# A change to a kernel

A Trainium2 kernel in Tile. Each change is traced through the code before it is run; then its result is given, and at the end why.

## The inputs

From the reference program:

~~~python
D_MODEL = 1024
BATCH = 1
SEQ = 256
DEPTH = 1
CHUNK = 64
Q_BLOCK = 128
POOL_WINDOWS = (2, 4, 8, 16)
N_POOL_GROUPS = len(POOL_WINDOWS)
POOL_GROUP_DIM = D_MODEL // 8
POOL_DIM = N_POOL_GROUPS * POOL_GROUP_DIM
N_HEADS = 8
HEAD_DIM = D_MODEL // 16
V_HEAD_DIM = 2 * HEAD_DIM
QK_DIM = N_HEADS * 2 * HEAD_DIM
V_DIM = N_HEADS * V_HEAD_DIM
IN_DIM = POOL_DIM + 2 * QK_DIM + V_DIM
D_FF = 4 * D_MODEL
N_BRANCHES = 2
EPS = 1e-6
GRID_W = 64
CTX_LEN = 256
MLA_HEADS = 8
MLA_NOPE = 64
MLA_ROPE = 32
MLA_QK = MLA_NOPE + MLA_ROPE
MLA_V = 64
Q_LORA = 384
KV_LORA = 256
NA_HEADS = 8
NA_DIM = 64
NA_WIN_H = 8
NA_WIN_W = 16
MIX_WIDTH = MLA_HEADS * MLA_V + NA_HEADS * NA_DIM
Q_COLS = Q_LORA + NA_HEADS * NA_DIM
KV_COLS = KV_LORA + MLA_ROPE + 2 * NA_HEADS * NA_DIM
N_GROUPS = 4
EXPERTS_PER_GROUP = 4
N_EXPERTS = N_GROUPS * EXPERTS_PER_GROUP
TOP_K_IN_GROUP = 2
D_EXPERT = 512
ROPE_THETA = 10000.0
NORM_EPS = 1e-6
MASK_VALUE = -1e30
_drawn_inputs = setup_inputs
def setup_inputs(seed=0):
    out = dict(first_inputs(seed))
    for name, value in second_inputs(seed + 1).items():
        if name != "x":
            out[name + "_2"] = value
    return out
def setup_inputs(seed=0):
    import zlib
    import numpy as np
    out = dict(_drawn_inputs(seed))
    spreads = {}
    factors = {'b_gate': 8.0,
     'ctx_2': 3.628,
     'b_mod_2': 5.407,
     'norm_attn_g_2': 8.0,
     'norm_ffn_g_2': 8.0,
     'q_a_norm_g_2': 8.0,
     'kv_a_norm_g_2': 8.0,
     'w_uq_2': 4.327,
     'na_rel_bias_2': 8.0,
     'b_router_group_2': 8.0,
     'b_router_expert_2': 31.8,
     'final_norm_g_2': 9.056}
    for name, (base, spread) in spreads.items():
        noise = np.random.default_rng([zlib.crc32(name.encode()), seed]).standard_normal(out[name].shape)
        drawn = base * np.exp(spread * noise) if base else spread * noise
        out[name] = __import__('jax').numpy.asarray(drawn.astype(out[name].dtype))
    for name, factor in factors.items():
        out[name] = (out[name] * factor).astype(out[name].dtype)
    return out
~~~

## The kernel

This version passes the check below. Parts that the changes do not touch are left out, as marked.

~~~python
import numpy as np
from contextlib import ExitStack, contextmanager
import concourse.bass as bass
import concourse.tile as tile
from concourse import bacc, mybir
from concourse._compat import with_exitstack
from concourse.bass_utils import run_bass_kernel_spmd
from concourse.masks import make_identity
F32 = mybir.dt.float32
F32R = mybir.dt.float32r
I32 = mybir.dt.int32
AF = mybir.ActivationFunctionType
OP = mybir.AluOpType
AX = mybir.AxisListType
PSUM = bass.MemoryType.PSUM
D = 1024
T = 256
H = 8
EPS = 1e-6
NEG = -1e30
LAMBDA_INIT = 0.2
SLOPES = [2.0 ** (-8.0 * (i + 1) / 8) for i in range(8)]
C_GMIX, C_BGATE, C_PSCALE, C_GFFN, C_GQ, C_GK, C_GSUB = 0, 8, 24, 28, 36, 37, 38
C_GATT, C_QA, C_KVA, C_C, C_CC = 39, 47, 50, 52, 60
C_BSH, C_BSC = 68, 76
NCOL = 84
FAR = 4096.0
CAP = 128.0
AHEAD_LOAD = 0
LAT_SFREE = 4.0
LAT_SQ = 2.2
LAT_RSTD = 4.5
LAT_K = 4.5
LAT_POOL = 4.5
LAT_NORM = 6.0
LAT_SM = 9.0
LAT_SPLIT = 3.0
# ... lines 38 to 43 left out
AHEAD_SPLIT = 300
CHAIN = 300
MM = 0.328
MODP = 0
MIXP = 1000
HEADP = 300
PREK = 1
PREO = 1
ACC2 = (0, 1, 5, 7)
TPB = ((4, 5), (4, 5), (4, 4), (4, 3))
MODW = 512
NAVB = 0
ROUTE = 3000
ROT = (None, 7, 12, 9, None, None, None, 0, 6, 3)
FFN_MOD = dict(enumerate(((0,), (1,), (16,), (2,), (3,), (17,), (4,), (5,), (18,), (6,), (7,), (19,), (20,), (21,), (22,), (23,))))
class Jobs:
    def __init__(self):
        self.clock = 0.0
        self.jobs = []
    def add(self, rank, gen):
        self.jobs.append([rank, self.clock, None, gen])
    def run(self):
        while self.jobs:
            ready = [j for j in self.jobs if j[1] <= self.clock and (j[2] is None or j[2]())]
            if not ready:
                self.clock = min(j[1] for j in self.jobs if j[1] > self.clock)
                continue
            job = min(ready, key=lambda j: j[0])
            try:
                step = next(job[3])
            except StopIteration:
                self.jobs.remove(job)
                continue
            cost, wait, cond = (step + (None,))[:3] if isinstance(step, tuple) else (step, 0.0, None)
            self.clock += cost
            job[1], job[2] = self.clock + wait, cond
@with_exitstack
def tile_two_blocks(ctx, tc, a, dbg=None, upto=99):
    nc = tc.nc
    consts = ctx.enter_context(tc.tile_pool(name="consts", bufs=1))
    act = ctx.enter_context(tc.tile_pool(name="act", bufs=1))
    wraw = ctx.enter_context(tc.tile_pool(name="wraw", bufs=4))
    whl = ctx.enter_context(tc.tile_pool(name="whl", bufs=4))
    wk = ctx.enter_context(tc.tile_pool(name="wk", bufs=2))
    dram = ctx.enter_context(tc.tile_pool(name="dram", bufs=1, space=bass.MemoryType.DRAM))
    pp = ctx.enter_context(tc.tile_pool(name="pp", bufs=1, space=PSUM))
    def big(slot, shape, dt, name):
        return act.tile(shape, dt, name=name, tag=f"B{slot}")
    def bank(i, name, dt=F32):
        return pp.tile([128, 512], dt, name=name, tag=f"P{i}")
    mm_i = [0]
    mm_banks = [(0, 1, 2)]
    def mmbank(name):
        b = mm_banks[0]
        mm_i[0] += 1
        return bank(b[mm_i[0] % len(b)], name)
    def dump(name, ap):
        if dbg is not None and name in dbg:
            nc.sync.dma_start(dbg[name], ap.bitcast(F32) if ap.dtype == F32R else ap)
    table = {"load": None, "uses": []}
    def order(later, earlier):
        tc.add_manual_dep(later, earlier.name, mybir.DependencyInfo(mybir.DependencyClass.NoSync,
                                                                    mybir.DependencyReason.DATA), reason="table order")
    def lut(*args, **kw):
        i = nc.scalar.activation(*args, **kw).ins
        if table["load"] is not None:
            order(i, table["load"])
        table["uses"].append(i)
        return i
    def use_table(name):
        i = nc.scalar.preload_act_table_set(name).ins
        for u in table["uses"]:
            order(i, u)
        table["load"] = i
        table["uses"] = []
    matmul, transpose = nc.tensor.matmul, nc.tensor.transpose
    def load(ap, shape=(128, 2048), slot=None):
        if slot is None:
            w = wraw.tile(list(shape), F32, name="w", tag="w")
        else:
            w = big(slot, list(shape), F32, "w")
        with tc.high_priority(offset=AHEAD_LOAD):
            nc.sync.dma_start(w, ap)
        return w
    early = []
    def split(src, n, after=None):
        hi = whl.tile([128, 1024], F32R, name="whi", tag="whi")[:, :n]
        lo = whl.tile([128, 1024], F32R, name="wlo", tag="wlo")[:, :n]
        with tc.high_priority(offset=AHEAD_SPLIT):
            i = nc.scalar.copy(hi, src).ins, nc.vector.tensor_sub(lo, src, hi).ins
            early[:] = [*early, *i][-4:]
        if after is not None:
            for n in range(2):
                order(i[n], after[n])
        return hi, lo
    def split_block(w, after=None):
        parts = [split(w[:, i * 1024:(i + 1) * 1024], 1024, after) for i in range(2)]
        def at(idx, width):
            o = idx * width
            g, r = divmod(o, 1024)
            return parts[g][0][:, r:r + width], parts[g][1][:, r:r + width]
        return at
    def mm3(out, w, x, start, stop):
        i = matmul(out, w[0], x[0], start=start, stop=False).ins
        matmul(out, w[0], x[1], start=False, stop=False)
        matmul(out, w[1], x[0], start=False, stop=stop)
        return i
    def dense_pair(wsrc, xs, name, kt=8, pb=None, raw=None):
        w = split_block(load(wsrc) if raw is None else raw)
        ps = (pb or mmbank(name))
        for m in range(2):
            for k in range(kt):
                hi, lo = w(k, 256)
                mm3(ps[:, m * 256:(m + 1) * 256], (hi[:, m * 128:(m + 1) * 128], lo[:, m * 128:(m + 1) * 128]),
                    (xs[0][:, k, :], xs[1][:, k, :]), k == 0, k == kt - 1)
        return ps
    def dense_steps(ps, w, xs, groups=(range(8),), width=256):
        n = 0
        for g in groups:
            for m in range(2):
                for k in g:
                    hi, lo = w(k, width)
                    o = ps[:, m * 256:(m + 1) * 256]
                    x = xs[0][:, k, :], xs[1][:, k, :]
                    c = slice(m * 128, (m + 1) * 128)
                    last = g is groups[-1] and k == g[-1]
                    matmul(o, hi[:, c], x[0], start=n == 0, stop=False, skip_group_check=True)
                    matmul(o, hi[:, c], x[1], start=False, stop=False, skip_group_check=True)
                    matmul(o, lo[:, c], x[0], start=False, stop=last, skip_group_check=True)
                    n += 1
                    yield MM
    use_table("silu_and_others")
    cols = consts.tile([128, NCOL], F32, name="cols")
    nc.sync.dma_start(cols, a["cols"])
    cs = consts.tile([128, 16], F32, name="cs")
    lut(cs, cols[:, C_C:C_C + 16], AF.Silu)
    use_table("natural_log_exp_and_others")
    xT = big(0, [128, 8, T], F32, "xT")
    first = wraw.tile([128, 2048], F32, name="w", tag="w")
    nc.sync.dma_start(xT[:, 0:2, :], a["xT"][:, 0:2, :])
    nc.sync.dma_start(first[:, 0:1024], a["w_in"][0][:, 0:1024])
    nc.sync.dma_start(xT[:, 2:4, :], a["xT"][:, 2:4, :])
    nc.sync.dma_start(xT[:, 4:6, :], a["xT"][:, 4:6, :])
    nc.sync.dma_start(first[:, 1024:2048], a["w_in"][0][:, 1024:2048])
    nc.sync.dma_start(xT[:, 6:8, :], a["xT"][:, 6:8, :])
    meanD = consts.tile([128, 1], F32, name="meanD")
    nc.gpsimd.memset(meanD, 1.0 / 1024)
    mean256 = consts.tile([128, 1], F32, name="mean256")
    nc.gpsimd.memset(mean256, 1.0 / 256)
    mean384 = consts.tile([128, 1], F32, name="mean384")
    nc.gpsimd.memset(mean384, 1.0 / 384)
    onesf = wk.tile([128, 128], F32, name="onesf", tag="nt", bufs=1)
    nc.gpsimd.memset(onesf, 1.0)
    ones_r = consts.tile([128, 128], F32R, name="ones_r")
    nc.vector.tensor_copy(ones_r, onesf)
    ones = ones_r.bitcast(F32)
    mean64 = consts.tile([128, 2], F32, name="mean64")
    nc.gpsimd.memset(mean64, 0.0)
    nc.gpsimd.memset(mean64[0:64, 0:1], 1.0 / 64)
    nc.gpsimd.memset(mean64[64:128, 1:2], 1.0 / 64)
    ident = consts.tile([128, 128], F32, name="ident")
    make_identity(nc, ident)
    dist = consts.tile([128, 384], F32, name="dist", tag="cA")
    pfix = consts.tile([128, 4, 16], F32, name="pfix", tag="cC")
    lam4 = consts.tile([128, 4], F32, name="lam4")
    neglam = lam4[:, 3:4]
    gq8 = consts.tile([128, 2], F32, name="gq8")
    def col(i, n=1):
        return cols[:, i:i + n]
    def small_inputs():
        nc.sync.dma_start(pfix, a["pfix"])
        nc.sync.dma_start(dist, a["dist"])
        lq = wk.tile([128, 256], F32, name="lq", tag="nt", bufs=1)
        nc.sync.dma_start(lq, a["lambda_qk"].to_broadcast([128, 256]))
        lscr = wk.tile([128, 64], F32, name="lscr", tag="am")
        nc.vector.tensor_tensor_reduce(out=lscr, in0=lq[:, 0:64], in1=lq[:, 64:128], scale=1.0, scalar=0.0,
# ... lines 220 to 222 left out
        lame = consts.tile([128, 2], F32, name="lame")
        lut(lame, lam4[:, 0:2], AF.Exp)
        nc.vector.tensor_sub(lam4[:, 2:3], lame[:, 1:2], lame[:, 0:1])
        nc.vector.tensor_scalar(lam4[:, 3:4], lam4[:, 2:3], -LAMBDA_INIT, None, op0=OP.add)
        nc.vector.tensor_scalar(gq8[:, 0:1], col(C_GQ), 0.125, None, op0=OP.mult)
        nc.vector.tensor_scalar(gq8[:, 1:2], col(C_GSUB), 1.0 - LAMBDA_INIT, None, op0=OP.mult)
    def scaled_split(hi, lo, src, gain):
        nc.scalar.activation(hi, src, AF.Copy, scale=gain)
        nc.vector.scalar_tensor_tensor(lo, src, gain, hi, op0=OP.mult, op1=OP.subtract)
    def copy_split(hi, lo, src):
        nc.scalar.copy(hi, src)
        nc.vector.tensor_sub(lo, src, hi)
    def small(n, name, bufs=2):
        return wk.tile([128, n], F32, name=name, tag=name, bufs=bufs)
    def rstd(out, v, n):
        y = small(16, "ry")[:, :n]
        t = small(16, "rt")[:, :n]
        lut(y, v, AF.Ln)
        e = lut(y, y, AF.Exp, scale=-0.5)
        nc.vector.tensor_mul(t, y, y)
        nc.vector.scalar_tensor_tensor(t, v, -0.5, t, op0=OP.mult, op1=OP.mult)
        nc.vector.scalar_tensor_tensor(out, t, 1.5, y, op0=OP.add, op1=OP.mult)
        return e
    def rstd_dve(out, v, n):
        y = small(4, "dy")[:, :n]
        t = small(4, "dt")[:, :n]
        nc.vector.tensor_scalar(y.bitcast(I32), v.bitcast(I32), 1, None, op0=OP.logical_shift_right)
        nc.vector.tensor_scalar(y.bitcast(I32), y.bitcast(I32), -1, 0x5f3759df, op0=OP.mult, op1=OP.add)
        for i in range(3):
            nc.vector.tensor_mul(t, y, y)
            nc.vector.scalar_tensor_tensor(t, v, -0.5, t, op0=OP.mult, op1=OP.mult)
            nc.vector.scalar_tensor_tensor(out if i == 2 else y, t, 1.5, y, op0=OP.add, op1=OP.mult)
    def squares(src):
        acc = None
        for p in range(4):
            sq = wk.tile([128, 2, T], F32, name="sq", tag="sq")
            nc.scalar.activation(sq, src[:, 2 * p:2 * p + 2, :], AF.Square)
            if acc is None:
                acc = wk.tile([128, T], F32, name="sqa", tag="ny")
                nc.vector.tensor_add(acc, sq[:, 0, :], sq[:, 1, :])
            else:
                nc.vector.tensor_add(sq[:, 0, :], sq[:, 0, :], sq[:, 1, :])
                nc.vector.tensor_add(acc, acc, sq[:, 0, :])
        return acc
    def mean_mm(ps, acc):
        for tb in range(2):
            matmul(ps[:, tb:tb + 1], acc[:, tb * 128:(tb + 1) * 128], meanD, start=True, stop=True)
    def rows_of_cols(ps, c):
        for tb in range(2):
            matmul(ps[:, tb * 128:(tb + 1) * 128], c[:, tb:tb + 1].to_broadcast([128, 128]), ident,
                             start=True, stop=True)
    macc = {}
    MOD_SLOT = {0: 5, 1: 6, 4: 7, 5: 8}
    @contextmanager
    def low_priority(n):
        p = tc.cur_priority
        tc.cur_priority = p + n
        yield
        tc.cur_priority = p + (tc.cur_priority - p - n)
# ... lines 282 to 302 left out
    def mod_sums(j):
# ... lines 304 to 320 left out
        parts = []
        for hf in range(2):
            f = slice(hf * 512, hf * 512 + 512)
            hi = wk.tile([128, 512], F32R, name="mhi", tag="ah")
            lo = wk.tile([128, 512], F32R, name="mlo", tag="al")
            copy_split(hi, lo, macc[j][:, f])
            parts.append((hi, lo))
        yield
        for hf in range(2):
            f = slice(hf * 512, hf * 512 + 512)
            ps = bank(7, "mod")
            matmul(ps, ones_r, parts[hf][0], start=True, stop=False)
            matmul(ps, ones_r, parts[hf][1], start=False, stop=True)
            if j == 4:
                nc.vector.scalar_tensor_tensor(a2row[:, f], ps, 1.0, a2row[:, f], op0=OP.add, op1=OP.mult)
            else:
                nc.scalar.copy(g2row[:, f], ps)
        yield
        if j == 4:
# ... lines 340 to 342 left out
            nc.vector.tensor_copy(a2col, ps[:, 0:8])
    xh = big(1, [128, 8, T], F32R, "xh")
    xl = big(2, [128, 8, T], F32R, "xl")
    for k in range(8):
        scaled_split(xh[:, k, :], xl[:, k, :], xT[:, k, :], col(C_GMIX + k))
    xs = (xh, xl)
    slot12 = big(12, [128, 2560], F32, "macc")
    kxb = slot12[:, 1024:1536]
    mse = consts.tile([128, 2], F32, name="mse")
    epsq = consts.tile([128, 2], F32, name="epsq")
    rcol = consts.tile([128, 2], F32, name="rcol")
    rb = consts.tile([128, T], F32, name="rb", tag="cB")
# ... lines 355 to 364 left out
    J = Jobs()
    done = set()
    ups = []
    def when(*names):
        return lambda: all(n in done for n in names)
    def stats():
        acc = squares(xT)
        yield 0, 9.0
        ms = bank(7, "ms")
        mean_mm(ms, acc)
        nc.vector.tensor_scalar(mse, ms[:, :2], EPS, None, op0=OP.add)
        nc.vector.tensor_scalar(epsq, mse, EPS, None, op0=OP.mult)
        rstd(rcol, mse, 2)
        yield 0.43, 2.0
        rb_ps = bank(7, "rb_ps")
        rows_of_cols(rb_ps, rcol)
        nc.vector.tensor_copy(rb, rb_ps[:, :T])
        small_inputs()
        yield 0.86, 0.5, when("u")
        for b in range(2):
            nc.vector.tensor_mul(upad[:, 2 * b:2 * b + 2, 16:], ups[b].rearrange("p (m t) -> p m t", m=2),
                                 rb.unsqueeze(1).to_broadcast([128, 2, T]))
        wg = big(11, [128, 2, 512], F32R, "wg")
        wgh, wgl = wg[:, 0], wg[:, 1]
        copy_split(wgh, wgl, load(a["w_grp"], (128, 512)))
        for g in range(4):
            yield 0, LAT_POOL
            pool_group(g, wgh, wgl)
            yield 0.35
    def pool_group(g, wgh, wgl):
# ... lines 395 to 397 left out
        while sh < w:
            nxt = wk.tile([128, 16 + T], F32, name="win", tag="sb0")
# ... lines 400 to 404 left out
        mixed = wk.tile([128, T], F32, name="pmix", tag="am")
        nc.vector.scalar_tensor_tensor(mixed, cur[:, 16:], 1.0 / w, upad[:, g, 16:], op0=OP.mult,
                                       op1=OP.subtract)
        mh = wk.tile([128, T], F32R, name="pmh", tag="ah")
        ml = wk.tile([128, T], F32R, name="pml", tag="al")
# ... lines 410 to 415 left out
        ps = mmbank("v")
# ... lines 417 to 427 left out
    def gate_block(g):
        half, j = divmod(g, 4)
        if gates[half] is None:
            gates[half] = big(10 + half, [128, 8, T], F32, "gate")
        ps = mmbank("gate")
        yield from dense_steps(ps, split_block(load(a["w_gate"][g])), xs)
        nc.vector.tensor_mul(gates[half][:, 2 * j:2 * j + 2, :], ps.rearrange("p (m t) -> p m t", m=2),
                             rb.unsqueeze(1).to_broadcast([128, 2, T]))
    pair = {}
    def qk_block(p, n):
        if n == 0:
            pair[p] = {"qk": big(5 + p % 2, [128, 4, 512], F32R, "qk"), "st": bank(7, "st"), "heads": 0}
        s = pair[p]
        w = split_block(load(a["w_in"][(2, 6)[n] + p]))
        ps = mmbank("q") if n == 0 else bank(2, "k")
        yield from dense_steps(ps, w, xs)
        sq = wk.tile([128, 512], F32, name="sq", tag="sq")
        nc.scalar.activation(sq, ps, AF.Square)
        if n == 0:
            scaled_split(s["qk"][:, 0, :], s["qk"][:, 1, :], ps, gq8[:, 0:1])
        J.add(1, qk_stats(p, n, sq, ps))
    def qk_stats(p, n, sq, ps):
# ... lines 450 to 470 left out
        kn = wk.tile([128, 512], F32, name="kn", tag="ny")
        nc.vector.scalar_tensor_tensor(kn, ps, col(C_GK), kxb, op0=OP.mult, op1=OP.mult)
# ... lines 473 to 476 left out
    PARTS = ((0, 128), (128, 256))
    s_free = [0.0]
    def head_lane(j):
        for p in range(4):
            yield 0, 0, when(("qk", p))
            yield 0, max(0.0, s_free[0] - J.clock)
            yield from head(p, j)
    def head(p, j):
# ... lines 485 to 496 left out
        for i in range(2):
# ... lines 498 to 500 left out
            bias = wk.tile([128, 384], F32, name="bias", tag="nt", bufs=1)
            st = wk.tile([128, 384], F32, name="sbias", tag=f"sb{i}")
# ... lines 503 to 527 left out
        am = wk.tile([128, 384], F32, name="am", tag="am")
# ... lines 529 to 536 left out
        ah = wk.tile([128, 384], F32R, name="ah", tag="ah")
        al = wk.tile([128, 384], F32R, name="al", tag="al")
# ... lines 539 to 552 left out
    def heads_norm(p):
# ... lines 554 to 558 left out
        on = wk.tile([128, 512], F32, name="on", tag="ny")
# ... lines 560 to 602 left out
    ml = big(4, [128, 8, T], F32R, "mergel")
    def run(gen):
        for _ in gen:
            pass
    wbp = None
    for p in range(4):
# ... lines 609 to 619 left out
        t1 = wk.tile([128, 512], F32, name="nt", tag="nt", bufs=1)
        t2 = wk.tile([128, 512], F32, name="sq", tag="sq")
        y = wk.tile([128, 512], F32, name="ny", tag="ny")
# ... lines 623 to 630 left out
    LATE = (range(6), range(6, 8))
    x1 = big(9, [128, 8, T], F32, "x1")
# ... lines 633 to 635 left out
        ps = mmbank("wo")
        run(dense_steps(ps, split_block(load(a["w_out"][p])), (mh, ml), LATE))
        x1p = x1[:, 2 * p:2 * p + 2, :].rearrange("p m t -> p (m t)")
# ... lines 639 to 641 left out
    r2 = consts.tile([128, T], F32, name="r2", tag="cB")
    def ffn_stats():
        acc = squares(x1)
        yield
        ms2 = bank(7, "ms2")
        mean_mm(ms2, acc)
        r2c = small(2, "mr")
        nc.vector.tensor_scalar(r2c, ms2[:, :2], EPS, None, op0=OP.add)
        nc.vector.reciprocal(r2c, r2c)
        yield
        r2_ps = bank(7, "r2_ps")
        rows_of_cols(r2_ps, r2c)
        nc.vector.tensor_copy(r2, r2_ps[:, :T])
    mcols = consts.tile([128, 64], F32, name="mcols", tag="cC")
# ... lines 656 to 660 left out
    def take(*shape):
        n = int(np.prod(shape))
        r = route[:, route_at[0]:route_at[0] + n]
        route_at[0] += n
        if len(shape) == 2:
            r = r.rearrange("p (a b) -> p a b", a=shape[0])
        elif len(shape) == 3:
            r = r.rearrange("p (a b c) -> p a b c", a=shape[0], b=shape[1])
        return r
# ... lines 670 to 673 left out
    def modulated(src, n, his, los, banks):
        acc = squares(src)
        yield
        ps = bank(banks[0], "ms")
        mean_mm(ps, acc)
        v = small(2, "mv")
        nc.vector.tensor_scalar(v, ps[:, :2], EPS, None, op0=OP.add)
        r = small(2, "mr")
        rstd(r, v, 2)
        yield
        ps = bank(banks[1], "mrow")
        rows_of_cols(ps, r)
        rrow = wk.tile([128, T], F32, name="rrow", tag="nt", bufs=1)
        nc.scalar.copy(rrow, ps[:, :T])
        for p in range(4):
            t = wk.tile([128, 2, T], F32, name="modt", tag="ny")
            f = wk.tile([128, 2, T], F32, name="modf", tag="am")
            nc.vector.tensor_mul(t, src[:, 2 * p:2 * p + 2, :], rrow.unsqueeze(1).to_broadcast([128, 2, T]))
            for m in range(2):
                k = 2 * p + m
                nc.scalar.activation(f[:, m, :], t[:, m, :], AF.Identity, bias=mcol[:, 2 * n, k:k + 1],
                                     scale=mcol[:, 2 * n + 1, k:k + 1])
            copy_split(his[:, 2 * p:2 * p + 2, :], los[:, 2 * p:2 * p + 2, :], f)
    ctx_state = {}
    def context():
        ctxT = big(3, [128, 8, T], F32, "ctxT")
        nc.sync.dma_start(ctxT, a["ctxT"])
        yield
        ch = big(4, [128, 8, T], F32R, "ch")
        cl = big(5, [128, 8, T], F32R, "cl")
        ctx_state["hc"] = (ch, cl)
        yield from modulated(ctxT, 1, ch, cl, (7, 7))
    plan = {0: [ffn_stats()], 1: [mod_sums(2)], 3: [mod_sums(3)], 6: [mod_sums(0)], 12: [mod_sums(1)], 11: [context()],
            13: [mod_sums(4)], 16: [mod_sums(5)]}
    live = []
    dn = [bank(3 + i, "dn") for i in range(4)]
    for s in range(17):
        if s < 16:
            ps = mmbank("up")
            run(dense_steps(ps, split_block(load(a["w_up"][s])), (fh, fl), LATE if s == 0 else (range(8),)))
            hr = wk.tile([128, 512], F32, name="ny", tag="ny")
            nc.scalar.activation(hr, ps, AF.Relu)
            hs = wk.tile([128, 512], F32, name="hs", tag="nt", bufs=1)
            nc.scalar.activation(hs, hr, AF.Square)
            hh = wk.tile([128, 512], F32R, name="hh", tag="sb0")
            hl = wk.tile([128, 512], F32R, name="hl", tag="sb1")
            copy_split(hh, hl, hs)
            nxt = (hh, hl)
        if s > 0:
            w = split_block(load(a["w_down"][s - 1]))
            for kk in range(2):
                hi, lo = w(kk, 1024)
                for m in range(8):
                    o = dn[m // 2][:, (m % 2) * 256:(m % 2 + 1) * 256]
                    start = s == 1 and kk == 0 and m % 2 == 0
                    stop = s == 16 and kk == 1
                    wh_, wl_ = hi[:, m * 128:(m + 1) * 128], lo[:, m * 128:(m + 1) * 128]
                    ah_, al_ = cur[0][:, kk * 256:(kk + 1) * 256], cur[1][:, kk * 256:(kk + 1) * 256]
                    for n, (u, v) in enumerate(((wh_, ah_), (wh_, al_), (wl_, ah_))):
                        matmul(o, u, v, start=start and n == 0, stop=stop and n == 2, skip_group_check=True)
        cur = nxt
        for i in FFN_MOD.get(s, ()):
            mod_block(i)
        live += plan.get(s, [])
        for g in list(live):
            if next(g, "end") == "end":
                live.remove(g)
    x1b = big(0, [128, 8, T], F32, "x1b")
    for p in range(4):
        t1 = wk.tile([128, 512], F32, name="nt", tag="nt", bufs=1)
        nc.vector.tensor_mul(t1.rearrange("p (m t) -> p m t", m=2), dn[p].rearrange("p (m t) -> p m t", m=2),
                             r2.unsqueeze(1).to_broadcast([128, 2, T]))
        nc.vector.tensor_add(x1b[:, 2 * p:2 * p + 2, :].rearrange("p m t -> p (m t)"), t1,
                             x1[:, 2 * p:2 * p + 2, :].rearrange("p m t -> p (m t)"))
    dump("x1b", x1b)
    mm_banks[0] = (0, 1)
    hxh = big(1, [128, 8, T], F32R, "hxh")
# ... lines 751 to 753 left out
    x1d = dram.tile([128, 8, T], F32, name="x1d")
    nc.scalar.dma_start(x1d, x1b)
    rope = consts.tile([128, 3, T], F32, name="rope", tag="cA")
    nc.scalar.dma_start(rope, a["rope"])
    foldf = wk.tile([128, 2, 128], F32, name="foldf", tag="sq")
    nc.scalar.dma_start(foldf, a["fold"])
    fold = consts.tile([128, 2, 128], F32R, name="fold", tag="cB")
    nc.vector.tensor_copy(fold, foldf)
    J = Jobs()
    done.clear()
    def tokens():
        g = modulated(x1b, 0, hxh, hxl, (7, 2))
        next(g)
        yield 0, 8.5
        next(g)
        yield 0.43, 1.8
        run(g)
        done.add("hx")
        yield 0.86
    nav = [big(7, [128, 4, 512], F32R, "navh"), big(8, [128, 4, 512], F32R, "navl")]
    def na_values():
        wv = [split_block(load(a["w_in2"][4 + b])) for b in range(2)]
        for n in range(2):
            if n == 1:
                yield 0, 3.0, when("hx")
            for b in range(2):
                ps = mmbank("nav")
                for tb in range(2):
                    for k in range(8):
                        mm3(ps[:, tb * 256:(tb + 1) * 256],
                            (srcs[n][0][:, k, tb * 128:(tb + 1) * 128], srcs[n][1][:, k, tb * 128:(tb + 1) * 128]),
                            wv[b](k, 256), k == 0, k == 7)
                        yield MM
                d = [v[:, 2 * n:2 * n + 2, b * 256:(b + 1) * 256] for v in nav]
                copy_split(d[0], d[1], ps.rearrange("p (t c) -> p t c", t=2))
    def proj(ps, w, c0, n, kt=8, width=256, x=None, koff=0):
        x = srcs[n] if x is None else x
        for k in range(kt):
            hi, lo = w(koff + k, width)
            mm3(ps, (hi[:, c0:c0 + 128], lo[:, c0:c0 + 128]), (x[0][:, k, :], x[1][:, k, :]), k == 0, k == kt - 1)
            yield MM
    def na_pair(p):
        w = split_block(load(a["w_in2"][p]))
        nb = load(a["na_bias"][p])
        t = big((3, 6)[p % 2], [128, 3, 512], F32R, "napair")
        psk = mmbank("nak")
        for n in range(2):
            yield from proj(psk[:, n * 256:(n + 1) * 256], w, 0, n)
        copy_split(t[:, 0, :], t[:, 1, :], psk)
        psq = mmbank("naq")[:, :T]
        yield from proj(psq, w, 128, 1)
        qh, ql = t[:, 2, 0:256], t[:, 2, 256:512]
        nc.scalar.activation(qh, psq, AF.Copy, scale=0.125)
        nc.vector.scalar_tensor_tensor(ql, psq, 0.125, qh, op0=OP.mult, op1=OP.subtract)
        J.add(0, ready(("na", p), 1.2))
        pair["na", p] = (qh, ql), (t[:, 0, :], t[:, 1, :]), nb
    def ready(name, wait):
        yield 0, wait
        done.add(name)
    def softmax_pv(name, qs, k, v, e, o, bias=None, scales=None, tb2=(4, 5)):
        ps = []
        for qb in range(2):
# ... lines 816 to 819 left out
            p = wk.tile([128, 512], F32, name="p", tag=("sb0", "sq")[qb])
# ... lines 821 to 837 left out
        for kp2 in range(2):
# ... lines 839 to 843 left out
            ph = wk.tile([128, 512], F32R, name="ph", tag=("ah", "sb1")[kp2])
            pl = wk.tile([128, 512], F32R, name="pl", tag=("al", "am")[kp2])
# ... lines 846 to 854 left out
    def pair_out(kind, p, j):
        def o():
            if (kind, p) not in late:
                late[kind, p] = bank(6, "o2")[0:64, :]
            return late[kind, p][:, j * 256:(j + 1) * 256]
        return o
    def head_end(kind, p, j):
        if kind not in late:
            late[kind] = big(0 if kind == "na" else 6, [128, 2, 4, T], F32R, "oT")
        r = slice(64 * j, 64 * j + 64)
        with tc.high_priority(offset=HEADP):
            copy_split(late[kind][r, 0, p, :], late[kind][r, 1, p, :], late[kind, p][:, j * 256:(j + 1) * 256])
        done.add((kind, "out", p, j))
    def lane(j):
# ... lines 869 to 886 left out
                                  scales=[rq[:, qb:qb + 1] for qb in range(2)], tb2=TPB[p])
            head_end("ml", p, j)
    kvn = big(9, [128, 2, 2, 512], F32R, "kvn")
    qkr = big(12, [128, 2560], F32R, "qkr")
    qlat = qkr[:, 0:1536].rearrange("p (n m t) -> p n m t", n=2, m=3)
    kr = qkr[:, 1536:2560].rearrange("p (n t) -> p n t", n=2)
    rq = consts.tile([128, 2], F32, name="rq")
    q2ms = consts.tile([128, 2], F32, name="q2ms")
    vm = []
    kp = []
    whead = {}
    def kv_lat(n, w):
        ps = mmbank("kvl")
        for m in range(2):
            yield from proj(ps[:, m * 256:(m + 1) * 256], w, m * 128, n)
        J.add(1, kv_norm(n, ps))
    def kv_norm(n, ps):
        sq = wk.tile([128, 512], F32, name="sqk", tag="nt", bufs=1)
        nc.scalar.activation(sq, ps, AF.Square)
        yield 0, 1.2
        st = bank(7, "kvst")
        for m in range(2):
            for tb in range(2):
                c = m * 256 + tb * 128
                matmul(st[:, tb:tb + 1], sq[:, c:c + 128], mean256, start=(m == 0 and tb == 0), stop=(m == 1),
                       skip_group_check=True)
        v = small(2, "mv")
        nc.vector.tensor_scalar(v, st[:, :2], EPS, None, op0=OP.add)
        r = small(2, "mr")
        rstd(r, v, 2)
        yield 0.86, 2.0
        rows_of_cols(st[:, 256:512], r)
        rrow = wk.tile([128, T], F32, name="rrow", tag="nt", bufs=1)
        nc.scalar.copy(rrow, st[:, 256:512])
        y = wk.tile([128, 2, T], F32, name="kvy", tag="ny")
        for m in range(2):
            nc.vector.scalar_tensor_tensor(y[:, m, :], ps[:, m * 256:(m + 1) * 256], col(C_KVA + m), rrow,
                                           op0=OP.mult, op1=OP.mult)
        t = slice(n * 256, (n + 1) * 256)
        copy_split(kvn[:, 0, :, t], kvn[:, 1, :, t], y)
        yield 0.86, 2.5
        done.add(("kv", n))
    def rope_q2():
        w = split_block(load(a["w_in2"][7]))
        ps = mmbank("kr")
        for n in range(2):
            yield from proj(ps[:, n * 256:(n + 1) * 256], w, 0, n)
        t = wk.tile([128, 512], F32, name="krt", tag="nt", bufs=1)
        nc.scalar.copy(t[:, 0:256], ps[:, 0:256])
        nc.vector.tensor_mul(t[:, 256:512], ps[:, 256:512], rope[:, 2, :])
        th = wk.tile([128, 512], F32R, name="krh", tag="ny")
        tl = wk.tile([128, 512], F32R, name="krl", tag="ny")
        copy_split(th, tl, t)
        q2 = mmbank("q2")[:, :T]
        yield from proj(q2, w, 128, 1)
        ps = mmbank("kr2")
        for n, f in ((0, 1), (1, 0)):
            c = slice(n * 256, (n + 1) * 256)
            matmul(ps[:, c], fold[:, f, :], th[:, c], start=True, stop=False)
            matmul(ps[:, c], fold[:, f, :], tl[:, c], start=False, stop=True)
        q_part(2, q2)
        copy_split(kr[:, 0, :], kr[:, 1, :], ps)
        yield 0.43
        yield from q_stats((2,))
    qsq = {}
    def q_part(m, ps):
        qsq[m] = wk.tile([128, T], F32, name="qsq", tag=("nt", "ny", "ny")[m], bufs=(1, None, None)[m])
        nc.scalar.activation(qsq[m], ps, AF.Square)
        scaled_split(qlat[:, 0, m, :], qlat[:, 1, m, :], ps, col(C_QA + m))
    def q_stats(ms):
        st = bank(7, "qst")
        for n, m in enumerate(ms):
            for tb in range(2):
                matmul(st[:, tb:tb + 1], qsq[m][:, tb * 128:(tb + 1) * 128], mean384, start=(n == 0 and tb == 0),
                       stop=(n == len(ms) - 1), skip_group_check=True)
        yield 0.43 * len(ms)
        if len(ms) == 1:
            nc.vector.tensor_scalar(q2ms, st[:, :2], EPS, None, op0=OP.add)
            return
        v = small(2, "mv")
        nc.vector.tensor_add(v, st[:, :2], q2ms)
        rstd(rq, v, 2)
        nc.vector.tensor_scalar(rq, rq, 96.0 ** -0.5, None, op0=OP.mult)
    def q_lat():
        w = split_block(load(a["w_in2"][8]))
        ps = mmbank("ql")
        for m in range(2):
            yield from proj(ps[:, m * 256:(m + 1) * 256], w, m * 128, 1)
            q_part(m, ps[:, m * 256:(m + 1) * 256])
    def ml_values():
        vm.extend([big(1, [128, 4, 512], F32R, "vmh"), big(2, [128, 4, 512], F32R, "vml")])
        wuvh, wuvl = split(load(a["w_uv"], (128, 1024)), 1024)
        for kb in range(4):
            ps = mmbank("vm")
            c = slice(kb * 128, (kb + 1) * 128)
            for k in range(2):
                mm3(ps, (kvn[:, 0, k, c], kvn[:, 1, k, c]),
                    (wuvh[:, k * 512:(k + 1) * 512], wuvl[:, k * 512:(k + 1) * 512]), k == 0, k == 1)
                yield 0.65
            copy_split(vm[0][:, kb, :], vm[1][:, kb, :], ps)
        done.add("vm")
    def ml_rotary():
        kp.extend([big(4, [128, 2, 2, 512], F32R, "kp0"), big(5, [128, 2, 2, 512], F32R, "kp1")])
        for b in range(2):
            for e in range(2):
                r = slice(64, 128) if e == 0 else slice(0, 64)
                nc.scalar.copy(kp[b][r, 0, e, :], kr[r, 0, :])
                nc.vector.tensor_copy(kp[b][r, 1, e, :], kr[r, 1, :])
    def mla_pair(p):
        if p % 2 == 0:
            whead[0] = split_block(load(a["w_head"][p // 2]))
        hi, lo = whead[0](p % 2, 1024)
        psq = mmbank("mq")
        for e in range(2):
            for k in range(3):
                o = k * 256 + e * 128
                mm3(psq[:, e * 256:(e + 1) * 256], (hi[:, o:o + 128], lo[:, o:o + 128]),
                    (qlat[:, 0, k, :], qlat[:, 1, k, :]), k == 0, k == 2)
                yield MM
        qf = wk.tile([128, 512], F32, name="qf", tag="ny")
        nc.vector.tensor_mul(qf.rearrange("p (e t) -> p e t", e=2), psq.rearrange("p (e t) -> p e t", e=2),
                             rope[:, 0:2, :])
        qt = big((3, 8)[p % 2], [128, 2, 512], F32R, "mq")
        qh, ql = qt[:, 0, :], qt[:, 1, :]
        copy_split(qh, ql, qf)
        psk = mmbank("mk")
        for k in range(2):
            o = 768 + k * 128
            mm3(psk, (hi[:, o:o + 128], lo[:, o:o + 128]), (kvn[:, 0, k, :], kvn[:, 1, k, :]), k == 0, k == 1)
            yield 0.65
        t = kp[p % 2]
        for e in range(2):
            r = slice(e * 64, e * 64 + 64)
            copy_split(t[r, 0, e, :], t[r, 1, e, :], psk[r, :])
        pair["ml", p] = qh, ql, t
        J.add(0, ready(("ml", p), 2.5))
    def feed2():
        yield from na_values()
        yield from na_pair(0)
        w = split_block(load(a["w_in2"][6]))
        yield from kv_lat(0, w)
        yield from na_pair(1)
        yield from kv_lat(1, w)
        yield 0, 0, when(("na", 0, 0), ("na", 0, 1))
        yield from na_pair(2)
        yield from rope_q2()
        yield 0, 0, when(("na", 1, 0), ("na", 1, 1))
        yield from na_pair(3)
        yield from q_lat()
        yield 0, 0, when(("kv", 0), ("kv", 1))
        yield from ml_values()
        yield from q_stats((0, 1))
        ml_rotary()
        yield 0, 0, when(("na", 2, 0), ("na", 2, 1))
        yield from mla_pair(0)
        yield 0, 0, when(("na", "out", 3, 0), ("na", "out", 3, 1))
        yield from mla_pair(1)
        for p in (2, 3):
            yield 0, 0, when(("ml", p - 2, 0), ("ml", p - 2, 1))
            yield from mla_pair(p)
        yield from mixed()
    def rest():
        for g in live:
            for _ in g:
                yield 0.86, 1.0
# ... lines 1052 to 1058 left out
    def tables():
        yield 0, 0, when(("na", 1, 0))
        nc.vector.tensor_mul(wra, wr, a2col.unsqueeze(2).to_broadcast([128, 8, 20]))
        ps = bank(7, "rb")
        for k in range(8):
            matmul(ps[:, 0:20], sh2col[:, k:k + 1].to_broadcast([128, 128]), wr[:, k, :], start=(k == 0), stop=(k == 7))
        nc.vector.tensor_add(br, br, ps[:, 0:20])
        yield 0.9
    raw_i = [0]
    first, pre = [], []
    def eload(ap):
        k = raw_i[0]
        raw_i[0] += 1
        return load(ap, slot=ROT[k % len(ROT)])
    acc2 = []
    wo_w = {}
    def mixed_tile(k, m):
        if m % 2 == 0 and len(acc2) < 4:
            acc2.append(bank(ACC2[m // 2], "wo2"))
        oT = late["na"] if k >= 4 else late["ml"]
        hi, lo = wo_w[k // 2](k % 2, 1024)
        c = slice(m * 128, (m + 1) * 128)
        o = acc2[m // 2][:, (m % 2) * 256:(m % 2 + 1) * 256]
        x = oT[:, 0, k % 4, :], oT[:, 1, k % 4, :]
        matmul(o, hi[:, c], x[0], start=k == 4 and m % 2 == 0, stop=False, skip_group_check=True)
        matmul(o, hi[:, c], x[1], start=False, stop=False, skip_group_check=True)
        return matmul(o, lo[:, c], x[0], start=False, stop=k == 3, skip_group_check=True).ins
# ... lines 1086 to 1108 left out
    beforef = wk.tile([128, 128], F32, name="beforef", tag="ny")
    nc.scalar.dma_start(beforef, a["before"])
    before = consts.tile([128, 128], F32R, name="before", tag="cA")
# ... lines 1112 to 1114 left out
    x2d = dram.tile([T, D], F32, name="x2d")
# ... lines 1116 to 1119 left out
    with tc.high_priority(offset=ROUTE + 500):
        for m in range(8):
            product = mixed_tile(3, m)
    for p in range(4):
        with tc.high_priority(offset=ROUTE):
# ... lines 1125 to 1133 left out
            for tb in range(2):
                sq = wk.tile([128, 256], F32, name="sqx", tag="sq")
# ... lines 1136 to 1143 left out
        t = wk.tile([128, 2, 256], F32, name="x2a", tag="am")
# ... lines 1145 to 1148 left out
        x2 = wk.tile([128, 2, 256], F32, name="x2", tag="al")
# ... lines 1150 to 1153 left out
    r2h = consts.tile([128, 2], F32R, name="r2h")
    r2l = take(2)
    L = take(2, 20)
    with tc.high_priority(offset=ROUTE):
# ... lines 1158 to 1162 left out
    def sequence(*groups):
        for g, n in zip(groups[:-1], groups[1:]):
            for later in n:
                for earlier in g:
                    order(later, earlier)
    with tc.high_priority(offset=ROUTE):
        logits = [nc.vector.scalar_tensor_tensor(L[:, tb, :], lg[:, tb * 32:tb * 32 + 20], r2x[:, tb:tb + 1], br,
                                                 op0=OP.mult, op1=OP.add).ins for tb in range(2)]
    def b4(ap, n=4):
        return ap.unsqueeze(2).to_broadcast([128, 2, n])
    idx8 = rt[:, 0:4].unsqueeze(1).to_broadcast([128, 2, 4])
    def first_max(oh, v, m):
        eq = take(2, 4)
        mi = take(2)
        nc.vector.reduce_max(m, v, axis=AX.X)
        nc.vector.tensor_tensor(eq, v, b4(m), op=OP.is_equal)
        nc.vector.tensor_mul(eq, eq, idx8)
        nc.vector.tensor_reduce(mi, eq, axis=AX.X, op=OP.min)
        return nc.vector.tensor_tensor(oh, idx8, b4(mi), op=OP.is_equal).ins
    gl = L[:, :, 0:4]
    ohr = consts.tile([128, 2, 4], F32R, name="ohr")
# ... lines 1184 to 1187 left out
    with tc.high_priority(offset=ROUTE):
# ... lines 1189 to 1237 left out
    most = consts.tile([128, 1], I32, name="most")
    def experts(part):
        use_table("silu_and_others")
        at = take(2)
        tgt = take(2)
        iota = wk.tile([128, 512], F32, name="iota", tag="ny")
        nc.scalar.dma_start(iota, a["iota"])
        S = []
        SR = []
        with tc.high_priority(offset=ROUTE):
# ... lines 1248 to 1250 left out
            for r in (r2h.bitcast(F32), r2l):
                for tb in range(2):
                    t = wk.tile([128, 512], F32R, name="S", tag=f"sb{tb}")
# ... lines 1254 to 1268 left out
        XG = [[], []]
        for d in range(8):
# ... lines 1271 to 1280 left out
            with tc.high_priority(offset=ROUTE):
                nc.scalar.activation(hi, ps, AF.Identity, bias=sh2col[:, d:d + 1])
                XL = nc.vector.scalar_tensor_tensor(lo, ps, sh2col[:, d:d + 1], hi, op0=OP.add, op1=OP.subtract).ins
        for tb in range(2):
            t = wk.tile([128, 512], F32, name="S1", tag=("ah", "al")[tb])
# ... lines 1286 to 1296 left out
        idx = consts.tile([128, 4], I32, name="idx", tag="idx")
        nc.vector.tensor_scalar(idx, fi, -1.0, rt[:, 10:11], op0=OP.mult, op1=OP.add)
        z = {}
        def residual(g):
            if g % 2 == 0:
                z["pair"] = big(2, [128, 2, D], F32, "z")
            z[g] = z["pair"][:, g % 2, :]
            nc.gpsimd.memset(z[g], 0.0)
            nc.gpsimd.indirect_dma_start(out=z[g], out_offset=None, in_=x2d[:, :],
                                         in_offset=bass.IndirectOffsetOnAxis(ap=idx[:, g:g + 1], axis=0),
                                         bounds_check=T - 1, oob_is_err=False)
# ... lines 1308 to 1323 left out
        def hidden(e):
            g, i = divmod(e, 4)
            sg = wk.tile([128, 512], F32, name="sg", tag="ny")
            lut(sg, gu_banks[e, 0], AF.Silu)
            h = wk.tile([128, 512], F32, name="h", tag="am")
# ... lines 1329 to 1335 left out
            th = wk.tile([128, 512], F32R, name="th", tag="ah")
            tl = wk.tile([128, 512], F32R, name="tl", tag="al")
# ... lines 1338 to 1354 left out
        def finish(g):
            with tc.high_priority(offset=CHAIN):
                finish_rows(g)
        def finish_rows(g):
            zz = z[g]
            mz = take(4)
            for hf in range(2):
                f = slice(hf * 512, hf * 512 + 512)
                t = wk.tile([128, 512], F32, name="zt", tag="ny")
                nc.vector.tensor_mul(t, ybank[g][hf], g2row[:, f])
                added = nc.vector.tensor_add(zz[:, f], zz[:, f], t).ins
                sq = wk.tile([128, 512], F32, name="sqz", tag="sq")
# ... lines 1367 to 1395 left out
def kernel(**inputs):
    arrays = layout(inputs)
    nc = bacc.Bacc("TRN2", target_bir_lowering=False, num_devices=1)
    aps = {n: nc.dram_tensor(n, v.shape, F32, kind="ExternalInput").ap() for n, v in arrays.items()}
    aps["out"] = nc.dram_tensor("out", (T, D), F32, kind="ExternalOutput").ap()
    with tile.TileContext(nc) as tc:
        tile_two_blocks(tc, aps)
    r = run_bass_kernel_spmd(nc, [arrays], core_ids=[0])
    return r.results[0]["out"].reshape(1, T, D)
def cols_of(v):
    v = np.ascontiguousarray(v).reshape(-1)
    return v.reshape(-1, 128).T
def blocks(w, width):
    K, M = w.shape
    return np.ascontiguousarray(
        w.reshape(K // 128, 128, M // width, width).transpose(2, 1, 0, 3).reshape(M // width, 128, -1))
# ... lines 1412 to 1418 left out
    parts = [i["g_mix"][0], i["b_gate"][0], i["pool_scale"][0], i["g_ffn"][0], gq, gk, i["g_sub"][0],
             i["norm_attn_g_2"][0], i["q_a_norm_g_2"][0], i["kv_a_norm_g_2"][0], i["c_2"][0], i["c_ctx_2"],
             i["b_mod_2"][0, :2 * D]]
# ... lines 1422 to 1446 left out
    q_lat, na_q, kv_lat, kr, na_k, na_v = np.split(w, np.cumsum([384, 512, 256, 32, 512]), axis=1)
# ... lines 1448 to 1452 left out
    nope, r1, r2 = uq[:, :, :64], uq[:, :, 64:80], uq[:, :, 80:]
# ... lines 1454 to 1508 left out
~~~

## The check

Each version is built for the chip and then run in the instruction-level simulator with its race detector on. The run must end, and the outputs must be finite and agree with the reference within bounds. A version can fail by a data race, a semaphore race, a deadlock, NaN or inf, wrong values, a read of memory that it has not written, or a refusal by the build. The simulator fills memory that was never written with NaN and refuses most reads of bytes that still belong to an earlier tile. Tile gives a tile its slot at its first write; tiles of one tag take their slots in the order in which the code first writes them, while other ready work may be reordered; a deadlock over slots is found when the kernel is built.

## Change 1, to the kernel above

~~~diff
--- before.py
+++ after.py
@@ -48,7 +48,9 @@
 MIXP = 1000
 HEADP = 300
 PREK = 1
-PREO = 1
+XDVE = 4
+WARM = 30
+X1P = 3000
 ACC2 = (0, 1, 5, 7)
 TPB = ((4, 5), (4, 5), (4, 4), (4, 3))
 MODW = 512
@@ -177,7 +179,6 @@
     nc.sync.dma_start(cols, a["cols"])
     cs = consts.tile([128, 16], F32, name="cs")
     lut(cs, cols[:, C_C:C_C + 16], AF.Silu)
-    use_table("natural_log_exp_and_others")
     xT = big(0, [128, 8, T], F32, "xT")
     first = wraw.tile([128, 2048], F32, name="w", tag="w")
     nc.sync.dma_start(xT[:, 0:2, :], a["xT"][:, 0:2, :])
@@ -203,6 +204,9 @@
     nc.gpsimd.memset(mean64[64:128, 1:2], 1.0 / 64)
     ident = consts.tile([128, 128], F32, name="ident")
     make_identity(nc, ident)
+    warm = bank(7, "warm")
+    for _ in range(WARM):
+        nc.tensor.matmul(warm[:, 0:128], ones_r, ones_r, start=True, stop=True)
     dist = consts.tile([128, 384], F32, name="dist", tag="cA")
     pfix = consts.tile([128, 4, 16], F32, name="pfix", tag="cC")
     lam4 = consts.tile([128, 4], F32, name="lam4")
@@ -344,7 +348,12 @@
     xh = big(1, [128, 8, T], F32R, "xh")
     xl = big(2, [128, 8, T], F32R, "xl")
     for k in range(8):
-        scaled_split(xh[:, k, :], xl[:, k, :], xT[:, k, :], col(C_GMIX + k))
+        if k < XDVE:
+            g = col(C_GMIX + k)
+            nc.vector.tensor_scalar(xh[:, k, :], xT[:, k, :], g, None, op0=OP.mult)
+            nc.vector.scalar_tensor_tensor(xl[:, k, :], xT[:, k, :], g, xh[:, k, :], op0=OP.mult, op1=OP.subtract)
+        else:
+            scaled_split(xh[:, k, :], xl[:, k, :], xT[:, k, :], col(C_GMIX + k))
     xs = (xh, xl)
     slot12 = big(12, [128, 2560], F32, "macc")
     kxb = slot12[:, 1024:1536]
@@ -369,6 +378,7 @@
         return lambda: all(n in done for n in names)
     def stats():
         acc = squares(xT)
+        use_table("natural_log_exp_and_others")
         yield 0, 9.0
         ms = bank(7, "ms")
         mean_mm(ms, acc)
@@ -739,12 +749,11 @@
             if next(g, "end") == "end":
                 live.remove(g)
     x1b = big(0, [128, 8, T], F32, "x1b")
-    for p in range(4):
-        t1 = wk.tile([128, 512], F32, name="nt", tag="nt", bufs=1)
-        nc.vector.tensor_mul(t1.rearrange("p (m t) -> p m t", m=2), dn[p].rearrange("p (m t) -> p m t", m=2),
-                             r2.unsqueeze(1).to_broadcast([128, 2, T]))
-        nc.vector.tensor_add(x1b[:, 2 * p:2 * p + 2, :].rearrange("p m t -> p (m t)"), t1,
-                             x1[:, 2 * p:2 * p + 2, :].rearrange("p m t -> p (m t)"))
+    with tc.high_priority(offset=X1P):
+        for p in range(4):
+            x1p = x1b[:, 2 * p:2 * p + 2, :]
+            nc.vector.tensor_mul(x1p, dn[p].rearrange("p (m t) -> p m t", m=2), r2.unsqueeze(1).to_broadcast([128, 2, T]))
+            nc.vector.tensor_add(x1p, x1p, x1[:, 2 * p:2 * p + 2, :])
     dump("x1b", x1b)
     mm_banks[0] = (0, 1)
     hxh = big(1, [128, 8, T], F32R, "hxh")
@@ -763,18 +772,23 @@
     done.clear()
     def tokens():
         g = modulated(x1b, 0, hxh, hxl, (7, 2))
-        next(g)
+        with tc.high_priority(offset=X1P):
+            next(g)
         yield 0, 8.5
-        next(g)
+        with tc.high_priority(offset=X1P):
+            next(g)
         yield 0.43, 1.8
-        run(g)
+        with tc.high_priority(offset=X1P):
+            run(g)
         done.add("hx")
         yield 0.86
     nav = [big(7, [128, 4, 512], F32R, "navh"), big(8, [128, 4, 512], F32R, "navl")]
     def na_values():
         wv = [split_block(load(a["w_in2"][4 + b])) for b in range(2)]
+        yield
         for n in range(2):
             if n == 1:
+                yield "context"
                 yield 0, 3.0, when("hx")
             for b in range(2):
                 ps = mmbank("nav")
@@ -887,16 +901,24 @@
                                   scales=[rq[:, qb:qb + 1] for qb in range(2)], tb2=TPB[p])
             head_end("ml", p, j)
     kvn = big(9, [128, 2, 2, 512], F32R, "kvn")
-    qkr = big(12, [128, 2560], F32R, "qkr")
-    qlat = qkr[:, 0:1536].rearrange("p (n m t) -> p n m t", n=2, m=3)
-    kr = qkr[:, 1536:2560].rearrange("p (n t) -> p n t", n=2)
+    lat = {}
     rq = consts.tile([128, 2], F32, name="rq")
     q2ms = consts.tile([128, 2], F32, name="q2ms")
     vm = []
     kp = []
     whead = {}
+    def split_aside(w, slots):
+        parts = []
+        for i in range(2):
+            t = big(slots[i], [128, 2048 if slots[i] != 12 else 2560], F32R, "aside")
+            copy_split(t[:, 0:1024], t[:, 1024:2048], w[:, i * 1024:(i + 1) * 1024])
+            parts.append(t)
+        def at(idx, width):
+            g, r = divmod(idx * width, 1024)
+            return parts[g][:, r:r + width], parts[g][:, 1024 + r:1024 + r + width]
+        return at
     def kv_lat(n, w):
-        ps = mmbank("kvl")
+        ps = bank(3, "kvl") if n == 0 else mmbank("kvl")
         for m in range(2):
             yield from proj(ps[:, m * 256:(m + 1) * 256], w, m * 128, n)
         J.add(1, kv_norm(n, ps))
@@ -927,6 +949,9 @@
         yield 0.86, 2.5
         done.add(("kv", n))
     def rope_q2():
+        qkr = big(12, [128, 2560], F32R, "qkr")
+        lat["q"] = qkr[:, 0:1536].rearrange("p (n m t) -> p n m t", n=2, m=3)
+        lat["kr"] = kr = qkr[:, 1536:2560].rearrange("p (n t) -> p n t", n=2)
         w = split_block(load(a["w_in2"][7]))
         ps = mmbank("kr")
         for n in range(2):
@@ -952,7 +977,7 @@
     def q_part(m, ps):
         qsq[m] = wk.tile([128, T], F32, name="qsq", tag=("nt", "ny", "ny")[m], bufs=(1, None, None)[m])
         nc.scalar.activation(qsq[m], ps, AF.Square)
-        scaled_split(qlat[:, 0, m, :], qlat[:, 1, m, :], ps, col(C_QA + m))
+        scaled_split(lat["q"][:, 0, m, :], lat["q"][:, 1, m, :], ps, col(C_QA + m))
     def q_stats(ms):
         st = bank(7, "qst")
         for n, m in enumerate(ms):
@@ -990,8 +1015,8 @@
         for b in range(2):
             for e in range(2):
                 r = slice(64, 128) if e == 0 else slice(0, 64)
-                nc.scalar.copy(kp[b][r, 0, e, :], kr[r, 0, :])
-                nc.vector.tensor_copy(kp[b][r, 1, e, :], kr[r, 1, :])
+                nc.scalar.copy(kp[b][r, 0, e, :], lat["kr"][r, 0, :])
+                nc.vector.tensor_copy(kp[b][r, 1, e, :], lat["kr"][r, 1, :])
     def mla_pair(p):
         if p % 2 == 0:
             whead[0] = split_block(load(a["w_head"][p // 2]))
@@ -1001,7 +1026,7 @@
             for k in range(3):
                 o = k * 256 + e * 128
                 mm3(psq[:, e * 256:(e + 1) * 256], (hi[:, o:o + 128], lo[:, o:o + 128]),
-                    (qlat[:, 0, k, :], qlat[:, 1, k, :]), k == 0, k == 2)
+                    (lat["q"][:, 0, k, :], lat["q"][:, 1, k, :]), k == 0, k == 2)
                 yield MM
         qf = wk.tile([128, 512], F32, name="qf", tag="ny")
         nc.vector.tensor_mul(qf.rearrange("p (e t) -> p e t", e=2), psq.rearrange("p (e t) -> p e t", e=2),
@@ -1021,10 +1046,16 @@
         pair["ml", p] = qh, ql, t
         J.add(0, ready(("ml", p), 2.5))
     def feed2():
-        yield from na_values()
+        v = na_values()
+        next(v)
+        w = split_aside(load(a["w_in2"][6]), (6, 12))
+        for s in v:
+            if s == "context":
+                yield from kv_lat(0, w)
+            else:
+                yield s
         yield from na_pair(0)
-        w = split_block(load(a["w_in2"][6]))
-        yield from kv_lat(0, w)
+        yield from kv_lat(1, w)
         yield from na_pair(1)
         yield from kv_lat(1, w)
         yield 0, 0, when(("na", 0, 0), ("na", 0, 1))
~~~

### Trace

1. The hunks in order.
 - Constants: `PREO` goes; `XDVE = 4`, `WARM = 30`, `X1P = 3000` arrive.
 - The early `use_table("natural_log_exp_and_others")` leaves the prologue.
 - 30 warm matmuls write `warm[:, 0:128]`, tag P7.
 - `xh`/`xl` for k = 0..3 are produced by the vector engine (B1, B2).
 - The table load reappears in `stats()` after `squares(xT)`.
 - `x1b` (B0) is built in place, without `t1` (tag nt), at high priority.
 - `tokens()` runs its steps at high priority.
 - `na_values` gains a bare `yield` and `yield "context"`.
 - `qkr` (B12) moves into `rope_q2`, reached through `lat`; `split_aside` writes B6 and B12; `kv_lat(0)` takes P3.
 - `q_part`, `ml_rotary` and `mla_pair` use `lat`.
 - `feed2` is reordered.

2. Constants. Is any removed name still used? No printed line reads `PREO`. Left-out lines might, and cannot be judged.

3. Warm matmuls. Are the operands written? `nc.vector.tensor_copy(ones_r, onesf)` precedes them and fills all 128×128 F32R elements. The output is 128 fp32 columns, 512 B of a 2 KiB bank, each matmul with `start=True, stop=True`. TensorE is the only party on P7 here, and the next P7 tile waits for the release of `warm`. Nothing reads `warm`, so its values cannot reach an output. Closed.

4. DVE split. For k = 0, `tensor_scalar(xh[:, 0, :], xT[:, 0, :], g, ...)` writes F32R with a [128, 1] fp32 scalar from `cols`, which was DMA-loaded. The following `scalar_tensor_tensor` reads `xh` back and writes `xl`. It is a same-engine read after write; the Trainium skill's Vector engine page says the pipeline drain does not make that safe, but Tile tracks the dependency through tile `xh`. Trip k = 3 is alike, and k = 4..7 keep `scaled_split`. All eight planes are written. Closed.

5. Table move. Can a function run without its table? `squares` uses Square, which is not passed through `lut`; the skill's ScalarE page calls cheap functions filler in every set. In `stats()`, `rstd` with Ln and Exp follows the new load, and `lut` orders them after it. Whether a left-out generator issues an Exp before the first step of `stats` cannot be seen.

6. `x1b`. For p = 0, `tensor_mul(x1p, dn[0]..., r2...)` writes columns 0:2, and `tensor_add(x1p, x1p, x1...)` updates them with identical element ranges. There is one PSUM input (`dn`) in the multiply and none in the add. p = 3 covers 6:8. The raised priority does not remove data dependencies. `tokens` reads `x1b` after these writes. Closed.

7. `lat`. Is each key set before use? `rope_q2` sets `lat["q"]` and `lat["kr"]` at its first step. `q_part(2, q2)` comes later in it, then `q_lat`, `ml_rotary` and `mla_pair`, all after it in `feed2`. Closed.

8. `feed2`, first part. `next(v)` consumes the bare `yield` after both `wv` splits. `split_aside(load(a["w_in2"][6]), (6, 12))` gives part 0 in B6 (2048 columns) and part 1 in B12 (2560 columns, of which 2048 are written). For width 256, idx 0..3 give g = 0 and idx 4..7 give g = 1; `parts[g][:, r:r + width]` is hi and the +1024 slice is lo. The reads stay in the written 2048. After the n = 0 trip, "context" runs `kv_lat(0, w)` on P3. Whether P3 has another user in a left-out line is not shown.

9. `feed2`, second part, with context lines included:
 `yield from na_pair(0)` / `yield from kv_lat(1, w)` / `yield from na_pair(1)` / `yield from kv_lat(1, w)`.
 Only `kv_lat(0, w)` was deleted from the old place; the old `kv_lat(1, w)` after `na_pair(1)` is an unchanged context line. The hunk header agrees: 10 − 3 + 9 = 16. So `kv_lat(1, w)` is traced twice, the second time after `na_pair(1)`.

10. Does the duplicate merely repeat work? By value it would: `kv_norm(1)` would rewrite `kvn[:, :, :, 256:512]` with the same numbers. The question is what `w` still holds. In `na_pair(1)`, `t = big((3, 6)[p % 2], [128, 3, 512], F32R, "napair")` with p = 1 is tag B6, in pool `act` with `bufs=1`. The aside part 0 is also B6, and `proj` in the second `kv_lat(1, w)` reads it at k = 0..3 for m = 0 and 1.

11. Slot order on B6. The aside tile was written first and releases only after all its accessors, the second `kv_lat(1)` matmuls among them. The first write of `napair` is `copy_split(t[:, 0, :], t[:, 1, :], psk)`. It must wait for that release. The same holds for `qh`/`ql`, `t[:, 2, ...]`, which evacuate `psq`.

12. Can the second `kv_lat(1)` run ahead of that and break the tie? Its output is `mmbank("kvl")`, since n = 1. The printed setting before this phase is `mm_banks[0] = (0, 1)`. `na_pair(1)` draws `psk`, then `psq`; with two banks, `kvl` lands on the bank of `psk`. For example: psk P1, psq P0, kvl P1. P1 has one slot, and `psk` releases only after `copy_split` has read it into `t`. That copy needs B6, B6 needs the second `kvl` matmuls, and those need P1. If some unseen draw shifted the parity, `kvl` would land on the bank of `psq`, whose only readers write `qh` and `ql` in the same `t`; the cycle is unchanged.

13. Could the first `kv_lat(1)` or another tile break it? The first call's `kvl` is an older tile on these banks, and its release by `kv_norm` helps only `psk`/`psq` to start. B12 plays no part: `qkr` is written in `rope_q2`, after both calls. Priorities reorder ready work only, and here neither side is ready. Every schedule reaches the cycle.

14. Remaining places. `ml_rotary` and `mla_pair` only rename reads. The high-priority blocks in `tokens` wrap `next` calls and change no tile.

15. Weighing. Steps 3 to 8 show no certain printed-line failure, with left-out lines noted. Steps 9 to 13 give a certain cycle: B6 aside → second `kv_lat(1)` → bank of `psk` or `psq` → `napair` in B6. It precludes stale reads or wrong values, because the slot is never handed over. The forecast is a deadlock over slots, expected to be reported when the kernel is built.

Verdict before the run: it deadlocks (chance of passing: 4 in 100).

### Result

The version deadlocked.

~~~text
DeadlockException: Deadlock detected!
Tile w_8200 (needed by I-8201, InstDMACopy from kernel.py::128) is waiting for a slot of tag 'B7' of pool 'act' (bufs=1); all of that tag's slots are held by navh_5442.
Tile w_8245 (needed by I-8246, InstDMACopy from kernel.py::128) is waiting for a slot of tag 'B9' of pool 'act' (bufs=1); all of that tag's slots are held by kvn_5444.
Tile kvl_6084 (needed by I-6085, InstMatmult from kernel.py::149) is waiting for a slot of tag 'P0' of pool 'pp' (bufs=1); all of that tag's slots are held by nak_5980.
Tile napair_5979 (needed by I-6055, InstTensorCopy from kernel.py::237) is waiting for a slot of tag 'B6' of pool 'act' (bufs=1); all of that tag's slots are held by aside_5496.
Tile nak_6224 (needed by I-6225, InstMatmult from kernel.py::149) is waiting for a slot of tag 'P1' of pool 'pp' (bufs=1); all of that tag's slots are held by naq_6057.
Tile whi_6617 (needed by I-6619, InstTensorCopy from kernel.py::135) is waiting for a slot of tag 'whi' (without tag= or offset=, a tile's tag is its name) of pool 'whl' (bufs=4); all of that tag's slots are held by whi_6213, whi_6217, whi_6408, whi_6412.
Tile w_6797 (needed by I-6798, InstDMACopy from kernel.py::128) is waiting for a slot of tag 'w' (without tag= or offset=, a tile's tag is its name) of pool 'wraw' (bufs=4); all of that tag's slots are held by w_5977, w_6221, w_6615, w_6625.
Tile w_8335 (needed by I-8336, InstDMACopy from kernel.py::128) is waiting for a slot of tag 'B0' of pool 'act' (bufs=1); all of that tag's slots are held by oT_6340.
If the tiles on a line above must be live at the same time, raise bufs= for their tag or give some of them another tag.
  line 1432, in kernel: with tile.TileContext(nc) as tc:
~~~

## Trying a fix

Steps 9 to 12 found it: `kvl_6084`, the second `kv_lat(1, w)`, waits for P0, held by `nak_5980`; the copy that would free it writes `napair_5979`, which waits for B6, held by `aside_5496`. Only the call before `na_pair(1)` may remain; keeping the later one instead would retain the cycle.

~~~diff
--- before.py
+++ after.py
@@ -1058,5 +1058,4 @@
         yield from kv_lat(1, w)
         yield from na_pair(1)
-        yield from kv_lat(1, w)
         yield 0, 0, when(("na", 0, 0), ("na", 0, 1))
         yield from na_pair(2)
~~~

With the repeat gone, the last read of `aside` in B6 precedes `na_pair(1)`, so `napair` gets its slot and frees `nak`; B12 is likewise free before `rope_q2`. `kv_norm(1)` still marks ("kv", 1). Remaining risks are the changed turn of banks P0 and P1, a left-out user of P3 beside the early `kv_lat(0, w)`, and values that the deadlock kept from being tested. None shows a fault in the printed lines. Chance of passing: 86 in 100.

The patched version passed the check.

The run confirms the try: with the repeated `kv_lat(1, w)` gone the build ends and the values agree. The patch cures the fault for the check and adds no order. It gives up only a recomputation of the same `kvn` half; the early `kv_lat(0, w)` and the aside split stay. The other hunks passed together, none alone, and the patched version was not run on a chip.

## Why change 1 failed

The deciding rule comes from the check's terms and the message: a tag with one slot passes it on only after its holder's last access, so a late read of the holder must not wait for anything that the next holder has to free. Before the change these lines were protected because `split_block` kept `w` in `whi`/`wlo`, so the late `kv_lat(1, w)` read nothing in B6.

On a chip. The build stops while the instructions are being ordered, so no program exists and nothing reaches a chip.

The trace in hindsight. Steps 9 to 12 decided it, and they hold but for one sentence of step 9; the message has the banks of step 12's example swapped, as that step allowed. Step 9 is wrong where it says that only `kv_lat(0, w)` was deleted from the old place: `w = split_block(load(a["w_in2"][6]))` above it went too. Step 5 leans on an inference, since the ScalarE page names relu, copy, identity and abs as filler, and Square is added to them by analogy. Steps 2, 5 and 8 leave doubts on unseen lines, and step 8 does not mention the printed earlier user of P3, `dn`. The patched version's pass settles these doubts for the check, since it keeps those lines.

To carry over. When a value moves into a single-slot tag, list every read of it, unchanged context lines included. Check that none waits, directly or through other work, for a write to the next tile of that tag, as here through a PSUM bank.
